# A change to a kernel

A Trainium2 kernel in raw Bass. Each change is traced through the code before it is run; then its result is given, and at the end why.

## The inputs

From the reference program:

~~~python
D_MODEL = 1024
BATCH = 1
SEQ = 256
DEPTH = 1
MEM_LEN = 256
BLOCK = 128
WINDOW = 128
EPS = 1e-6
DA_HEADS = 8
DA_HEAD_DIM = 64
DA_V_DIM = 2 * DA_HEAD_DIM
WA_HEADS = 16
WA_KV_HEADS = 4
WA_HEAD_DIM = 64
XA_HEADS = 4
XA_HEAD_DIM = 256
N_BRANCH = 3
DA_QK_W = DA_HEADS * 2 * DA_HEAD_DIM
DA_V_W = DA_HEADS * DA_V_DIM
WA_Q_W = WA_HEADS * WA_HEAD_DIM
WA_KV_W = WA_KV_HEADS * WA_HEAD_DIM
XA_W = XA_HEADS * XA_HEAD_DIM
GATE_W = N_BRANCH * D_MODEL
IN_WIDTHS = (DA_QK_W, DA_QK_W, DA_V_W, WA_Q_W, WA_KV_W, WA_KV_W, XA_W, GATE_W)
IN_W = sum(IN_WIDTHS)
N_EXPERTS = 16
EC_FACTOR = 2
D_EXPERT = 2048
LAMBDA_STD = 0.1
DEPTH_2 = 2
N_MIXERS = 2
HEAD_DIM = 64
N_HEADS = D_MODEL // HEAD_DIM
MIX_WIDTH = N_HEADS * HEAD_DIM
N_KV_A = max(1, N_HEADS // 8)
N_KV_B = max(1, N_HEADS // 4)
MOBA_BLOCK = 256
MOBA_TOPK = 3
MOBA_Q_CHUNK = 16
ROPE_THETA = 10000.0
NORM_EPS = 1e-5
NEG = -1e30
N_LAYERS_A = (DEPTH_2 + 1) // 2
N_LAYERS_B = DEPTH_2 // 2
DEPTH_3 = 2
D_FF = 2816
def setup_inputs(seed=0):
    out = dict(first_inputs(seed))
    for name, value in second_inputs(seed + 1).items():
        if name != "x":
            out[name + "_2"] = value
    for name, value in third_inputs(seed + 2).items():
        if name != "x":
            out[name + "_3"] = value
    return out
def setup_inputs(seed=0):
    import zlib
    import numpy as np
    out = dict(_drawn_inputs(seed))
    spreads = {}
    factors = {'mem_norm_g': 2.672, 'da_lambda_k2': 4.067}
    for name, (base, spread) in spreads.items():
        noise = np.random.default_rng([zlib.crc32(name.encode()), seed]).standard_normal(out[name].shape)
        drawn = base * np.exp(spread * noise) if base else spread * noise
        out[name] = __import__('jax').numpy.asarray(drawn.astype(out[name].dtype))
    for name, factor in factors.items():
        out[name] = (out[name] * factor).astype(out[name].dtype)
    return out
~~~

## The kernel

This version passes the check below. Parts that the changes do not touch are left out, as marked.

~~~python
from contextlib import ExitStack
import numpy as np
import concourse.bass as bass
from concourse import mybir
F32 = mybir.dt.float32
FR = mybir.dt.float32r
ALU = mybir.AluOpType
ACT = mybir.ActivationFunctionType
AX = mybir.AxisListType
P = 128
T = 256
D = 1024
# ... lines 13 to 23 left out
for _n, _c in (("attn_norm_g", 8), ("mem_norm_g", 8), ("ffn_norm_g", 8), ("final_norm_g", 8), ("norm_g_2", 16),
# ... lines 25 to 93 left out
class Count:
    def __init__(self, sem):
        self.sem, self.n, self.at, self.dry = sem, 0, {}, True
    def inc(self, *names):
# ... lines 98 to 100 left out
        return self.sem, 1
    def mark(self, name):
        assert self.at.setdefault(name, self.n) == self.n, name
    def val(self, name):
        return self, self.at.get(name, 0) if self.dry else self.at[name]
class Landed:
    def __init__(self, sem):
        self.sem, self.n = sem, 0
    def one(self):
        self.n += 16
        return self.sem, 16
class Met:
    def __init__(self):
        self.seen = {}
    def new(self, *marks):
        for count, v in marks:
            if v > self.seen.get(count, 0):
                self.seen[count] = v
                yield count.sem, v
# ... lines 120 to 129 left out
    def next(self):
        self.i += 1
        return self.ids[(self.i - 1) % len(self.ids)]
class Load:
    def __init__(self, parts, n=0):
        self.parts, self.n, self.slot, self.value, self.pair = parts, n, None, None, None
        self.before, self.pair_before = [], None
# ... lines 137 to 145 left out
def run(g):
    for _ in g:
        pass
# ... lines 149 to 165 left out
class Program:
    def __init__(self, nc, A, out, ctx):
        self.A, self.out = A, out
        def sb(name, cols):
            return ctx.enter_context(nc.sbuf_tensor(name, [P, cols], F32))
        def sem(name):
            return ctx.enter_context(nc.semaphore(name))
# ... lines 173 to 181 left out
        self.xw, self.ptw, self.tw = self.U_(41, 3), self.U_(44, 1), self.U_(45, 2)
        self.late = self.U_(40, 3)
        self.ps = ctx.enter_context(nc.psum_tensor("ps", [P, 8, 512], F32))
        self.pe, self.act = Count(sem("tensor_wrote")), Count(sem("scalar_wrote"))
        self.dve, self.pool = Count(sem("vector_wrote")), Count(sem("gpsimd_wrote"))
# ... lines 187 to 192 stand in the diff
        self.stored = sem("output_stored")
        self.WH, self.WL = [self.R_(u, 2) for u in (0, 4, 8, 12, 12, 18)], [self.R_(u, 2) for u in (2, 6, 10, 14, 16, 20)]
        self.XP = (self.R_(8, 2), self.R_(10, 2))
        sm = self.sm
        self.SINK, self.NSINK = sm[:, 0:32], sm[:, 288:320]
        self.LAM = sm[:, 32:288].rearrange("p (a b) -> p a b", a=4)
        self.LV = sm[:, 320:328]
        self.ST = sm[:, 384:512].rearrange("p (r c) -> p r c", r=4)
        self.RSTD, self.SM2 = sm[:, 512:768], sm[:, 768:1024]
        self.CB = self.cst[:, NFIRST:NFIRST + BIG]
        self.IDN = self.C("ident")
# ... lines 204 to 209 stand in the diff
            i += 1
        assert u + n <= PARTS[i + 1]
        return tensors[i][:, (u - PARTS[i]) * U:(u + n - PARTS[i]) * U]
    def U_(self, u, n):
# ... lines 214 to 216 left out
    def B(self, i, n=1):
        return self.U_(12 + 2 * i, 2 * n)
# ... lines 219 to 224 left out
    def V(self, name, i=0):
        o = VEC[name][0] + i
        return self.vec[:, o:o + 1]
    def bank(self, name):
        return self.ps[:, self.where.get(name, 0), :]
    def plan(self):
        A = self.A
        self.loads, self.at = [], {}
        slots, rows = list(range(4)), lambda src: src.rearrange("(k p) n -> p k n", p=P)
        count, pairs, in_unit, in_pair, ring, landed = [0], [0], {}, {}, [0, 1], {}
        def add(parts, n=0):
            load, q = Load(parts, n), len(self.loads)
            load.slot = slots[count[0] % len(slots)]
            count[0] += 1
            unit, size = PLACES[load.slot]
            units = range(unit, unit + size, 2)
            load.before = sorted({in_unit[u] for u in units if u in in_unit})
            in_unit.update((u, q) for u in units)
            landed[load.slot] = landed.get(load.slot, 0) + 16 * len(parts)
            load.value = (self.landed[load.slot], landed[load.slot])
            if n:
                load.pair = ring[pairs[0] % len(ring)]
                pairs[0] += 1
                load.pair_before = in_pair.get(load.pair)
                in_pair[load.pair] = q
            self.loads.append(load)
# ... lines 251 to 277 left out
        columns("daq", W1, 0, 1024)
# ... lines 279 to 294 left out
        for x in range(16):
# ... lines 296 to 310 left out
            else:
                for j in range(2):
                    add([(lambda s: s, A["w_exp_down"][x, 8 * j * P:8 * (j + 1) * P, :].rearrange("(p r) n -> p (r n)", r=8))])
                continue
# ... lines 315 to 368 left out
    def slot_opens(self, slot):
        unit = PLACES[slot][0]
# ... lines 371 to 382 left out
    def base(self, q):
        return self.U_(*PLACES[self.loads[q].slot])
    def pair_w(self, q):
        load = self.loads[q]
        return self.WH[load.pair][:, 0:load.n], self.WL[load.pair][:, 0:load.n]
    def pair_free(self, q, h):
        before = self.loads[q].pair_before
        at = self.at
        stage = {at["ffn00.in"] + 2: "final2", at["ffn00.in"] + 3: "final2"}
        if q in (at["qa0"], at["k0"]):
            return [self.pe.val(("raw", self.expert_last[4 * self.loads[q].pair]))]
        if q in stage:
            return self.over(stage[q])
        if self.loads[q].pair == 5:
            return [self.pe.val(("used", self.x3_readers[q], 1))]
        if q == at["o0"]:
            return [self.dve.val(("final1", "o", 7))]
        if 0 <= q - at["rwkv.o"] < 4:
            return [[self.pe.val(("used", before, h))], [self.pe.val(("ps", "W2", 1, 1))], [self.pe.val("chunks"), self.pool.val("vb0")],
                    [self.pe.val("chunks")]][q - at["rwkv.o"]]
        if q in (at["sgu.out"] + 6, at["sgu.out"] + 7):
            return [self.pe.val(("ps", "mix", 7)), self.dve.val(("mix", 7))]
        return [self.pe.val(("used", before, h))] if before is not None else []
    def over(self, stage):
        return [c.val(("over", stage)) for c in (self.pe, self.act, self.dve, self.pool)]
    def end(self, count, stage):
        count.mark(("over", stage))
    def halves(self, name):
# ... lines 411 to 417 stand in the diff
                for w in S.new(self.dve.val("lam_sums")):
                    e.wait_ge(*w)
                e.dma_start(self.WR, A["w_router"].rearrange("(k p) n -> p k n", p=P)).then_inc(*self.router_in.one())
            for b in load.before:
                if self.loads[b].n:
                    for w in S.new(self.act.val(("hi", b, 1)), self.dve.val(("lo", b, 1))):
# ... lines 424 to 427 left out
            if not load.before and load.slot >= 4:
                for w in S.new(*self.slot_opens(load.slot)):
                    e.wait_ge(*w)
            if q == self.at["rwkv.o"] + 1:
                for w in S.new(self.pe.val(("ps", "Gt", 5, 1, 1))):
# ... lines 433 to 438 stand in the diff
            elif q == 3:
                e.dma_start(self.sm[:, 0:16], A["wa_sink"].partition_broadcast(P)).then_inc(*self.rest_in.one())
                e.dma_start(self.sm[:, 16:32], A["sinks_a_2"].partition_broadcast(P)).then_inc(*self.rest_in.one())
                for i, n in enumerate(("da_lambda_q1", "da_lambda_k1", "da_lambda_q2", "da_lambda_k2")):
                    e.dma_start(self.LAM[:, i, :], A[n].partition_broadcast(P)).then_inc(*self.rest_in.one())
                for c in (slice(NFIRST, TABLES.start), slice(TABLES.stop, NCONST)):
                    e.dma_start(self.cst[:, c], A["consts"][:, c]).then_inc(*self.rest_in.one())
            elif q == self.at["qb0"]:
                for w in S.new(self.pe.val(("ps", "moe15", 3))):
                    e.wait_ge(*w)
                e.dma_start(self.cst[:, TABLES], A["consts"][:, TABLES]).then_inc(*self.tables_in.one())
# ... lines 450 to 456 left out
    def a_ahead(self, e, q):
        for i in (q, q + 1):
            if i < self.a_next or i >= len(self.loads) or not self.loads[i].n:
                continue
            self.a_next = i + 1
            for h in range(2):
                self.a_hi(e, i, h)
# ... lines 464 to 470 stand in the diff
        for i in range(self.a_next - 1, q):
            self.a_ahead(e, i)
# ... lines 473 to 479 stand in the diff
    def v_upto(self, e, q):
        for i in range(self.v_next - 1, q):
            self.v_ahead(e, i)
    def v_ahead(self, e, q):
        for i in (q, q + 1):
            if i < self.v_next or i >= len(self.loads) or not self.loads[i].n:
                continue
# ... lines 487 to 536 left out
    def t_proj(self, e, name, n, x, ready, ring, freed, in_last=None):
        for c in range(n):
            yield from self.t_fm(e, name, c, self.at[name] + c, x, ready, ring, freed, in_last if c == n - 1 else None)
# ... lines 540 to 654 left out
    def v_bound(self, e, name, banks, old, scale, rows, rows_landed, pair, ahead=None):
# ... lines 656 to 668 left out
        def scaled(tt):
# ... lines 670 to 676 left out
            for f in range(2):
# ... lines 678 to 680 left out
                e.scalar_tensor_tensor(out=X[:, tt, c], in0=X[:, tt, c], scalar=mv[:, 0:1], in1=g[:, c], op0=ALU.subtract,
                                       op1=ALU.mult).then_inc(*dve.inc(n("gained", f)))
# ... lines 683 to 686 left out
                for w in self.Vw.new(dve.val(n("gained", f)), dve.val(n("rstd"))):
# ... lines 688 to 737 left out
    def a_copy_rows(self, dst):
        def evacuate(e, name, load):
            for c, tt, v in self.halves_of(load):
# ... lines 741 to 755 left out
    def by_dve(self, name):
        return lambda c: [(self.dve, ("out", name, c))]
    def t_rms(self, e, name, tmp, ring, fs=range(8), first=True, last=True):
        if first:
            self.rms_free = self.take(ring.next(), name, (self.act, (name, "sd")))
        for n, f in enumerate(fs):
            added = self.pool.val((name, "sum")) if f < 2 and name != "n1" else self.act.val((name, "sq", f // 2))
# ... lines 763 to 768 left out
    def g_sum(self, e, name, tmp, j, last=False):
        to, v = F(tmp)[:, 0:2, :], F(tmp)[:, 2 * j:2 * j + 2, :]
        for w in self.Gw.new(self.act.val((name, "sq", 0)), self.act.val((name, "sq", j)), *([self.pool.val((name, "sum", self.summed))] if self.summed else [])):
# ... lines 772 to 774 left out
    def a_square(self, e, name, src, tmp, j, ready):
        for w in self.Aw.new(*ready):
            e.wait_ge(*w)
        v = slice(2 * j, 2 * j + 2)
        e.activation(F(tmp)[:, v, :], F(src)[:, v, :], ACT.Square).then_inc(*self.act.inc((name, "sq", j)))
    def a_squares_of(self, name, src, tmp, ready=()):
        def evacuate(e, proj, c):
            if c:
                self.a_square(e, name, src, tmp, c - 1, [self.dve.val(("out", proj, c - 1)), *ready])
# ... lines 784 to 797 left out
    def v_normed(self, e, name, src, dst, gain, pair=None, dst_ready=()):
        for f in range(10):
            if f < 8:
                for w in self.Vw.new(self.dve.val((name, "rstd")), *dst_ready):
                    e.wait_ge(*w)
                e.scalar_tensor_tensor(out=F(dst)[:, f, :], in0=F(src)[:, f, :], scalar=self.V(*gain(f)), in1=self.RSTD,
# ... lines 804 to 811 left out
    def a_split(self, e, name, src, pair, ready, fs=range(8), scale=1.0):
# ... lines 813 to 816 left out
    def v_split(self, e, name, src, pair, fs=range(8), scale=1.0):
        for f in fs:
            for w in self.Vw.new(self.act.val((name, "h", f))):
                e.wait_ge(*w)
            hi, lo, s = f_(F(pair[0])[:, f, :]), F(pair[1])[:, f, :], F(src)[:, f, :]
            done = self.dve.inc((name, "l", f))
            if scale == 1.0:
                e.tensor_tensor(lo, s, hi, ALU.subtract).then_inc(*done)
            else:
                e.scalar_tensor_tensor(out=lo, in0=s, scalar=scale, in1=hi, op0=ALU.mult, op1=ALU.subtract).then_inc(*done)
    def t_to_tm(self, e, name, src, ring, ready, act_alone=False):
# ... lines 828 to 850 left out
    def t_to_fm(self, e, name, src, ring, ready, freed, js=range(4)):
# ... lines 852 to 1039 left out
    def mix_places(self):
        B, R = self.B, self.R
# ... lines 1042 to 1044 left out
        self.daq, self.dak, self.dav, self.waq, self.mk, self.mv, self.xaq = B(3), B(4), B(5), B(6), B(9), B(8), B(1)
        self.wak, self.wav = F(B(7)[:, 0:512], 2), tm(B(7)[:, 1024:1536])
        self.odt, self.merged = B(0), B(5)
        self.xg = both(self.pr(5, 6), F)
        self.op, self.xp2, self.mgp = self.pr(3, 4), self.pr(6, 0), (self.R_(18, 2), self.R_(44, 2))
        self.NLAM, self.SUBG = self.LV[:, 5:6], self.LV[:, 6:7]
# ... lines 1051 to 1060 stand in the diff
            e.wait_ge(*w)
        next(dak)
        self.t_rms(e, "mem", self.B(9), KB, (0, 1))
        run(dak)
        run(self.t_rows(e, "dav", H, self.halves("n1"), KB, self.rows_by(act, "dav")))
# ... lines 1066 to 1078 left out
        def dense_a():
            yield from self.t_proj(e, "mk", 4, mp, self.halves("mem"), DB, self.by_act("mk"))
            yield from self.t_rows(e, "mv", mp, self.halves("mem"), DB, self.rows_by(act, "mv"))
            yield from self.t_proj(e, "waq", 4, H, self.halves("n1"), DB, self.by_act("waq"))
            yield from self.t_proj(e, "wak", 1, H, self.halves("n1"), DB, self.by_act("wak"))
            yield from self.t_proj_tm(e, "wav", 256, H, self.halves("n1"), DB, self.by_act("wav"))
            yield from self.t_proj(e, "xaq", 4, H, self.halves("n1"), DB, self.by_act("xaq"))
        weave(self.t_attention(e, "da", 8, self.score_pair(lambda i: F(self.daq)[:, i, :], lambda i: F(self.dak)[:, i, :]),
                               1, da_values, da_scores), dense_a(), 26, 37)
        self.end(self.pe, "wa_in")
        def dense_b():
            yield from self.t_rows(e, "gate0", H, self.halves("n1"), DB, self.rows_by(act, "gate0"))
            for js in ((0, 1), (2, 3)):
                self.t_to_fm(e, "oda", tm(self.odt), DB, [self.dve.val("oda")],
                             lambda j: [(act, ("oda", "h", 2 * j)), (self.dve, ("oda", "l", 2 * j))], js)
                yield
            yield from self.t_rows(e, "da_o", both(self.op, F), self.halves("oda"), DB, self.rows_by(self.dve, "da_o"))
            yield from self.t_rows(e, "gate1", H, self.halves("n1"), DB, self.rows_by(act, "gate1"))
# ... lines 1097 to 1117 left out
        def dense_c():
            yield from self.t_rows(e, "gate2", H, self.halves("n1"), DB, self.rows_by(act, "gate2"))
            yield from self.t_rows(e, "wa_o", both(self.op, F), self.halves("wa"), DB, self.rows_by(self.dve, "wa_o"))
# ... lines 1121 to 1125 left out
        for n, step in enumerate(self.t_rows(e, "xa_o", both(self.xp2, F), self.halves("xa"), DB, self.rows_by(self.dve, "xa_o"))):
# ... lines 1127 to 1129 left out
        OUT = Ring(0, 1, 2, 3)
        self.t_fm_two(e, "out", self.at["out"], both(self.mgp, F), self.halves("merged"), OUT, self.by_dve("out"), lambda: merged(1))
        for c in range(2, 4):
            run(self.t_fm(e, "out", c, self.at["out"] + c, both(self.mgp, F), self.halves("merged"), OUT, self.by_dve("out"),
                          (lambda: self.t_rms(e, "ffn", self.CB, Ring(4), (0, 1), last=False)) if c == 3 else None))
# ... lines 1135 to 1149 stand in the diff
        self.a_upto(e, 1)
        daq, dak = self.a_proj(e, "daq", 4), self.a_proj(e, "dak", 4, self.a_copy(F(self.dak)))
        for step in range(7):
            next(daq)
            if step in (2, 4, 6):
                self.a_normed(e, "n1", self.B(8), self.XP, {2: (0, 1, 2), 4: (3, 4, 5), 6: (6, 7)}[step])
        for w in self.Aw.new(self.rest_all, self.dve.val("lam_sums")):
            e.wait_ge(*w)
        e.activation(self.LV[:, 2:4], self.LV[:, 0:2], ACT.Exp).then_inc(*act.inc("lam_exp"))
        for j in range(4):
            self.a_square(e, "mem", self.B(0), self.B(9), j, [self.pe.val(("ps", "n1"))])
        self.a_sqrt_table(e)
        run(daq)
        for c in range(4):
            next(dak)
            if c == 0:
                for w in self.Aw.new(self.dve.val(("out", "daq", 3))):
# ... lines 1167 to 1171 left out
        run(self.a_proj(e, "dav", 4, self.a_copy_rows(tm(self.dav))))
# ... lines 1173 to 1197 left out
        def gate(dst, ready=()):
            def evacuate(e, name, load):
                for c, tt, v in self.halves_of(load):
# ... lines 1201 to 1239 left out
        run(self.a_proj(e, "xa_o", 4))
# ... lines 1241 to 1243 left out
        merged_hi((2, 3))
        run(self.a_proj(e, "out", 4, self.a_squares_of("ffn", self.x, self.CB)))
        self.end(act, "mix")
    def v_mix(self, e):
# ... lines 1248 to 1267 stand in the diff
        def q_out(e, name, c):
            for w in self.Vw.new(self.pe.val(("ps", name, c)), dve.val(("n1", "rstd"))):
                e.wait_ge(*w)
            e.scalar_tensor_tensor(out=F(self.daq)[:, 2 * c:2 * c + 2, :], in0=it(self.bank((name, c))), scalar=0.125,
                                   in1=self.RSTD.unsqueeze(1).broadcast_to((P, 2, T)), op0=ALU.mult, op1=ALU.mult).then_inc(*dve.inc(("out", name, c)))
            for step in range(4 if c < 2 else 2 if c == 2 else 0):
                next(n1, None)
        daq, dak = self.v_proj(e, "daq", 4, q_out), self.v_proj(e, "dak", 4)
        for step in range(5):
            next(daq)
        for w in self.Vw.new(self.rest_all):
# ... lines 1279 to 1286 left out
        run(daq)
# ... lines 1288 to 1293 left out
        e.tensor_scalar(LV[:, 6:7], self.V("da_subln_g"), 1.0 - LAM_INIT, None, ALU.mult).then_inc(*dve.inc("subg"))
# ... lines 1295 to 1297 left out
        mem = self.v_normed(e, "mem", self.B(0), self.B(8), lambda f: ("mem_norm_g", f), self.pr(6, 7),
                            [self.act.val(("n1", "h", 7)), dve.val(("n1", "l", 7))])
# ... lines 1300 to 1305 left out
        run(mem)
        run(self.v_proj(e, "dav", 4))
# ... lines 1308 to 1330 left out
        def oda_split(js):
            for j in js:
                hi, lo = (F(v)[:, 2 * j:2 * j + 2, :] for v in self.op)
                for w in self.Vw.new(self.act.val(("oda", "h", 2 * j))):
                    e.wait_ge(*w)
                e.scalar_tensor_tensor(out=lo, in0=it(self.bank(("oda", j))), scalar=self.SUBG, in1=f_(hi), op0=ALU.mult,
                                       op1=ALU.subtract).then_inc(*dve.inc(("oda", "l", 2 * j), ("oda", "l", 2 * j + 1)))
        def branch(G, gate, add):
            def evacuate(e, name, load):
                for c, tt, v in self.halves_of(load):
# ... lines 1341 to 1345 left out
                for c, tt, v in self.halves_of(load) if add else ():
# ... lines 1347 to 1376 left out
        def merged_lo(js):
            for j in js:
                hi, lo = (F(v)[:, 2 * j:2 * j + 2, :] for v in self.mgp)
                for w in self.Vw.new(self.act.val(("merged", "h", 2 * j))):
                    e.wait_ge(*w)
                e.scalar_tensor_tensor(out=lo, in0=it(self.bank(("merged", j))), scalar=0.5, in1=f_(hi), op0=ALU.mult,
# ... lines 1383 to 1387 left out
        run(xa_o)
# ... lines 1389 to 1392 left out
        def gained(e, name, c):
            residual(e, name, c)
            for f in (2 * c, 2 * c + 1):
                for w in self.Vw.new(dve.val(("out", name, c))):
                    e.wait_ge(*w)
                e.tensor_scalar(F(self.h2)[:, f, :], F(self.x)[:, f, :], self.V("ffn_norm_g", f), None, ALU.mult).then_inc(*dve.inc(("ffn", "o", f)))
        run(self.v_proj(e, "out", 4, gained))
        self.end(dve, "mix")
    def v_residual(self, X):
        def evacuate(e, name, c):
            d = X[:, 2 * c:2 * c + 2, :]
            for w in self.Vw.new(self.pe.val(("ps", name, c))):
                e.wait_ge(*w)
            e.tensor_tensor(d, it(self.bank((name, c))), d, ALU.add).then_inc(*self.dve.inc(("out", name, c)))
        return evacuate
    def g_mix(self, e):
        for w in self.Gw.new(self.first_all):
            e.wait_ge(*w)
        for j in range(1, 4):
            self.g_sum(e, "mem", self.B(9), j, j == 3)
        for stage in ("da_in", "wa_in", "xa_in"):
            self.end(self.pool, stage)
        self.end(self.pool, "xo_in")
        self.end(self.pool, "merged")
        for j in range(1, 3):
# ... lines 1418 to 1420 left out
        B, SM2 = self.B, self.SM2
# ... lines 1422 to 1434 left out
    def t_moe(self, e):
# ... lines 1436 to 1440 left out
        for r in range(2):
            for j in range(4):
# ... lines 1443 to 1445 left out
                for w in self.Tw.new(*free, dve.val(("ffn", "o", k)), (self.router_in, 16)):
# ... lines 1447 to 1495 left out
        for x in range(16):
# ... lines 1497 to 1501 left out
            for i in range(8 // rows):
                for bb in (ba, bu):
                    for r in range(rows):
                        k = rows * i + r
                        for j in range(4):
                            for w in self.Tw.new(self.loads[q].value, dve.val(("xe", x // 4, 0)) if k < 4 else act.val(("xe", x // 4, 1)), *free):
                                e.wait_ge(*w)
                            t = e.matmul(ps[32 * j:32 * j + 32, bb, :], XE[:, k, c:c + 32], k_(self.base(q), rows)[:, r, 512 * j:512 * j + 512],
# ... lines 1510 to 1524 left out
            for i in range(4 if x in (0, 15) else 8):
                for w in self.Tw.new(*free, dve.val(("moe prod", x))):
                    e.wait_ge(*w)
                if x in (0, 15):
                    t = e.transpose(ps[:, b, i * P:(i + 1) * P], S1[:, i:i + 4 * P - 3:4], self.IDN)
                    continue
# ... lines 1531 to 1538 left out
            for j in range(loads):
                for r in range(rows):
                    for c in range(2):
                        o = 64 * c + 32 * (r % 2)
                        for w in self.Tw.new((self.row_in[r], 16) if q == self.tail else self.loads[q].value, dve.val(("prodT", x)), *free):
                            e.wait_ge(*w)
                        at = 32 * (loads * r + j)
                        t = e.matmul(ps[o:o + 32, b, :], self.AT_[x % 2][:, at:at + 32],
                                     k_(self.base(q), rows)[:, r, 512 * c:512 * c + 512], start=j == 0 and r < 2, stop=j == loads - 1 and r >= rows - 2)
# ... lines 1548 to 1562 left out
    def a_moe(self, e):
        pe, act = self.pe, self.act
        self.a_sqrt_table(e)
        self.a_square(e, "ffn", self.x, self.CB, 3, [self.dve.val(("out", "out", 3))])
# ... lines 1567 to 1699 left out
    def a_gained_hi(self, e, name, src, hi, gain, j, ready):
        for f in (2 * j, 2 * j + 1):
            for w in self.Aw.new(*ready):
                e.wait_ge(*w)
            e.activation(hi[:, f, :], F(src)[:, f, :], ACT.Copy, scale=gain(f)).then_inc(*self.act.inc((name, "h", f)))
    def v_gained_lo(self, e, name, src, lo, gain, j):
        hi = self.H3[0] if name == "final2" else self.H[0]
        for f in (2 * j, 2 * j + 1):
            for w in self.Vw.new(self.act.val((name, "h", f))):
                e.wait_ge(*w)
            e.scalar_tensor_tensor(out=lo[:, f, :], in0=F(src)[:, f, :], scalar=gain(f), in1=f_(hi[:, f, :]), op0=ALU.mult,
# ... lines 1711 to 1737 left out
    def t_second(self, e):
        DB, OB, RB = Ring(0, 1), Ring(6, 7), Ring(4, 5)
# ... lines 1740 to 1749 left out
        def first_chunk(name, q, ready):
            wp, b = both(self.pair_w(q), k_), DB.next()
# ... lines 1752 to 1761 left out
        for l in range(2):
            nkv, n = (2, 4)[l], "%d" % l
            kd, vt, norm = self.kd(nkv), self.vt(nkv), "norm2" + n
            ready, by_q = self.halves(norm), self.by_act("q" + n)
# ... lines 1766 to 1768 left out
            else:
                run(self.t_fm(e, "q" + n, 0, self.at["qa" + n], H, ready, DB, by_q,
                              lambda: self.t_rms(e, norm, self.B(9), Ring(7), (0, 1, 6, 7))))
            run(self.t_proj(e, "k" + n, 1, H, ready, DB, self.by_act("k" + n)))
            rope("q" + n, F(self.qb), 0, ("out", "q" + n, 0), [])
            run(self.t_fm(e, "q" + n, 1, self.at["qb" + n], H, ready, DB, by_q))
# ... lines 1775 to 1778 left out
            run(self.t_proj_tm(e, "v" + n, 64 * nkv, H, ready, DB, self.by_act("v" + n)))
# ... lines 1780 to 1783 left out
            def dense_z():
                yield from self.t_fm(e, "q" + n, 2, self.q_load(n, 2), H, ready, DB, by_q)
                yield
                yield from self.t_fm(e, "q" + n, 3, self.q_load(n, 3), H, ready, DB, by_q)
# ... lines 1788 to 1791 left out
                yield from self.t_proj(e, "z" + n, 4, H, ready, DB, lambda c: [(dve, ("scaled", "z" + n, c))])
# ... lines 1793 to 1798 left out
            run(self.t_proj(e, "o" + n, 4, both(self.zp, F), self.halves("gated" + n), Ring(0, 1, 3, 4), self.by_dve("o" + n)))
            self.end(self.pe, "layer" + n)
    def a_second(self, e):
        act, dve = self.act, self.dve
        for j in (0, 2, 1, 3):
            self.a_gained_hi(e, "norm20", self.x, self.H[0], lambda f: self.G20[:, f:f + 1], j, [dve.val(("out", "moe15", j)), act.val("w20")])
# ... lines 1805 to 1808 left out
        for j in range(4):
            self.a_square(e, "final1", self.x, self.B(0), j, [])
        for l in range(2):
# ... lines 1812 to 1862 left out
            after, hi = ("final2", self.H3[0]) if l else ("norm21", self.H[0])
            gain = (lambda f: self.V("final_g_2", f)) if l else (lambda f: self.V("norm_g_2", 8 + f))
            def gained(c):
                self.a_gained_hi(e, after, self.x2, hi, gain, c, [dve.val(("out", "o" + n, c))])
                self.a_square(e, after, self.x2, self.B(9), c, [])
            def chunk(e, name, c):
                if c:
                    gained(c - 1)
                if c == 3:
                    self.a_ahead(e, self.at["ffn00.in"] if l else self.at["qa1"])
            run(self.a_proj(e, "o" + n, 4, chunk))
            self.end(act, "layer" + n)
            gained(3)
            self.a_sqrt_table(e)
        self.end(act, "final2")
    def v_second(self, e):
# ... lines 1879 to 1892 left out
        for l in range(2):
# ... lines 1894 to 1899 left out
            for w in self.Vw.new(dve.val((norm, "rstd")), (self.tables_in, 16)):
# ... lines 1901 to 1918 left out
            def own_norm():
                if l == 0:
# ... lines 1921 to 1923 left out
                    for f in range(8):
                        for w in self.Vw.new(dve.val(("final1", "rstd"))):
                            e.wait_ge(*w)
                        e.scalar_tensor_tensor(out=F(self.x2)[:, f, :], in0=F(self.x)[:, f, :], scalar=self.V("final_norm_g", f), in1=self.SM2,
# ... lines 1928 to 1992 left out
            gain = (lambda f: self.V("final_g_2", f)) if l else (lambda f: self.V("norm_g_2", 8 + f))
            residual = self.v_residual(F(self.x2))
            def gained(c):
                self.v_gained_lo(e, after, self.x2, lo, gain, c)
                for f in (2 * c, 2 * c + 1) if l else ():
                    e.tensor_scalar(F(self.B(6))[:, f, :], F(self.x2)[:, f, :], gain(f), None, ALU.mult).then_inc(*dve.inc((after, "u", f)))
            def chunk(e, name, c):
                if c:
                    gained(c - 1)
# ... lines 2002 to 2004 left out
            run(self.v_proj(e, "o" + n, 4, chunk))
            self.end(dve, "layer" + n)
            gained(3)
        self.end(dve, "final2")
    def third_places(self):
        B, sm = self.B, self.sm
# ... lines 2011 to 2039 left out
    def a_ffn(self, e, name):
        act = self.act
        self.end(act, name + ".in")
        q, o, hi = self.at[name + ".in"], self.at[name + ".out"], F(self.ffn_pair[0], 22)
        def rounded(c):
            for w in self.Aw.new(self.pe.val(("ps", name, "t", c)), *self.over(name + ".in")):
                e.wait_ge(*w)
            e.activation(hi[:, 2 * c:2 * c + 2, :], it(self.bank((name, "t", c))), ACT.Copy).then_inc(*act.inc((name, "h", c)))
# ... lines 2048 to 2061 left out
    def v_ffn(self, e, name):
        dve = self.dve
        self.end(dve, name + ".in")
        q, o, hi, lo = self.at[name + ".in"], self.at[name + ".out"], F(self.ffn_pair[0], 22), F(self.ffn_pair[1], 22)
        def rest(c):
# ... lines 2067 to 2069 left out
            e.tensor_tensor(lo[:, v, :], it(self.bank((name, "t", c))), f_(hi[:, v, :]), ALU.subtract).then_inc(*dve.inc((name, "l", c)))
# ... lines 2071 to 2089 left out
    def t_third(self, e):
# ... lines 2091 to 2098 left out
        final2 = self.halves("final2")
# ... lines 2100 to 2157 left out
    def g_rest(self, e):
        A, pool = self.A, self.pool
# ... lines 2160 to 2164 left out
        def rows(u, i):
            e.dma_start(self.U_(u, 2), A["ln_rows"][i].partition_broadcast(P)).then_inc(*self.rows_in.one())
# ... lines 2167 to 2178 left out
        e.dma_start(self.U_(30, 2), A["b_in_v"].partition_broadcast(P)).then_inc(*self.side[0].one())
        rows(28, 0)
        past("ffn00.in", "sgu_in")
        e.dma_start(self.U_(26, 2), A["sgu_ln_g_3"].partition_broadcast(P)).then_inc(*self.side[0].one())
        e.dma_start(self.U_(28, 2), A["sgu_ln_b_3"].partition_broadcast(P)).then_inc(*self.side[0].one())
        rows(44, 1)
        past("sgu_v")
        e.dma_start(self.U_(8, 2), A["spT"]).then_inc(*self.side[1].one())
        e.dma_start(self.U_(10, 2), A["b_sp"].partition_broadcast(P)).then_inc(*self.side[1].one())
# ... lines 2188 to 2197 left out
        e.dma_start(self.late[:, 0:sum(CT[n] for n in LATE)], A["consts2"]).then_inc(*self.late_in.one())
# ... lines 2199 to 2238 left out
    def a_sgu(self, e):
# ... lines 2240 to 2250 left out
        def gelu(e, name, c):
            for i in range(2):
                for w in self.Aw.new(self.pe.val(("ps", name, c))):
                    e.wait_ge(*w)
                e.activation(self.u[:, 2 * c + i, :], it(self.bank((name, c)))[:, i, :], ACT.Gelu,
                             bias=self.V("sgu_b_in_3", 2 * c + i)).then_inc(*act.inc(*([("gelu_u", c)] if i else [])))
# ... lines 2257 to 2352 left out
        U_, B = self.U_, self.B
# ... lines 2354 to 2418 left out
    def t_rwkv(self, e):
# ... lines 2420 to 2435 left out
        for j in range(4):
            banks = [(b + 1 + 2 * j + n) % 8 for n in range(2)]
            free = [w for n in range(2) for w in self.take(banks[n], ("wa"[n], j), (act, ("wa"[n], j)))]
            for i in range(2):
                f = 2 * j + i
                for n in range(2):
                    for w in self.Tw.new(*free, act.val("z2"), self.loads[q2].value):
# ... lines 2443 to 2447 left out
        def by_head(name, weights, src, freed, ready, ring=FB):
# ... lines 2449 to 2456 left out
        gr = self.t_proj(e, "rwkv.r", 4, both(self.XP, F), self.halves("x0"), FB, self.by_act("rwkv.r"))
        next(gr)
        next(gr)
        by_head("ksq", sel, BV, (act, "knorm_sqrt"), [act.val("ksq"), (self.late_in, 16)])
# ... lines 2461 to 2470 left out
        run(gr)
        pe.mark("r_done")
        gw = k_(self.base(g1)[:, 0:1280])
        for name, c, n in (("z3", 0, P), ("z4", P, 32)):
            b = FB.next()
            free = self.take(b, name, (act, name))
            for k in range(8):
                for w in self.Tw.new(*free, dve.val(("x5", "o", 7)), self.loads[g1].value):
# ... lines 2479 to 2481 left out
        v_halves = self.t_proj_tm(e, "rwkv.v", 1024, both(self.XV, F), self.halves("x2"), Ring(7), self.by_act("rwkv.v"))
        next(v_halves)
        gv = self.base(g2)
        def gate(tt, banks):
            for c, b in banks:
                cc = slice(c * 512, c * 512 + 512)
                free = self.take(b, ("g", tt, c), (act, ("g", tt, c)))
                for w in self.Tw.new(*free, act.val("z4"), self.loads[g2].value):
# ... lines 2490 to 2547 left out
        for lev in range(1, 6):
# ... lines 2549 to 2560 left out
            elif lev == 4:
                run(v_halves)
# ... lines 2563 to 2653 left out
        ready, base = self.bound_ready("gated"), self.at["rwkv.o"]
        for tt in range(2):
# ... lines 2656 to 2664 left out
            for c in range(2):
                q = base + 2 * c
# ... lines 2667 to 2680 left out
    def a_rwkv(self, e):
# ... lines 2682 to 2685 left out
        def rounded(name, src, hi, ready):
            for f in range(8):
                for w in self.Aw.new(dve.val((name, "o", f)), *ready):
                    e.wait_ge(*w)
                e.activation(F(hi)[:, f, :], F(src)[:, f, :], ACT.Copy).then_inc(*act.inc((name, "h", f)))
# ... lines 2691 to 2694 left out
        def k_out(c):
            for i in range(2):
                for w in self.Aw.new(pe.val(("ps", "rwkv.k", c))):
                    e.wait_ge(*w)
                e.activation(F(KK)[:, 2 * c + i, :], self.bank(("rwkv.k", c))[:, i * T:(i + 1) * T], ACT.Copy,
                             scale=self.V("rwkv_k_k_3", 2 * c + i)).then_inc(*act.inc(("kk0", 2 * c + i)))
            out("rwkv.k", c, K_)
        def sigmoids(n, dst):
            for j in range(4):
                for i in range(2):
                    for w in self.Aw.new(pe.val(("ps", n, j))):
                        e.wait_ge(*w)
                    e.activation(F(dst)[:, 2 * j + i, :], self.bank((n, j))[:, i * T:(i + 1) * T], ACT.Sigmoid,
                                 bias=self.V("rwkv_%s0_3" % n, 2 * j + i)).then_inc(*act.inc(*([(n, j)] if i else [])))
# ... lines 2709 to 2739 left out
        for f in range(8):
# ... lines 2741 to 2743 left out
            e.activation(d, d, ACT.Copy, scale=self.V("rwkv_k_a_3", f)).then_inc(*act.inc(("ka", f)))
# ... lines 2745 to 2845 left out
    def v_rwkv(self, e):
# ... lines 2847 to 2858 left out
        def mixed(name, m, f, dst, ready):
            for w in self.Vw.new(dve.val(("shifted", f // 4)), *ready):
                e.wait_ge(*w)
            e.scalar_tensor_tensor(out=F(dst)[:, f, :], in0=XX[:, f, :], scalar=self.V("rwkv_mu_3", 8 * m + f), in1=X[:, f, :],
                                   op0=ALU.mult, op1=ALU.add).then_inc(*dve.inc((name, "o", f)))
        def rest(name, f, src, pair, ready=()):
# ... lines 2865 to 2891 left out
        for w in self.Vw.new((self.late_in, 16)):
# ... lines 2893 to 2962 left out
        masked("N", "ml0", self.T_, "N", [pe.val("r_done"), pe.val(("ps", "z4")), act.val(("hi", v0, 1)), dve.val(("lo", v0, 1))])
# ... lines 2964 to 3105 left out
    def g_rwkv(self, e):
        A, pe, act, dve, pool = self.A, self.pe, self.act, self.dve, self.pool
        m3 = lambda v: v.rearrange("p (a s) -> p a s", s=64)
        for w in self.Gw.new(pe.val("bv_free")):
            e.wait_ge(*w)
        e.dma_start(self.gg, A["rwkv_gn_g_3"].partition_broadcast(P)).then_inc(*self.side[1].one())
        e.dma_start(self.gb, A["rwkv_gn_b_3"].partition_broadcast(P)).then_inc(*self.side[1].one())
        VG, row = tm(self.rkk), lambda v: v.unsqueeze(1).broadcast_to((P, 2, 1024))
        each = lambda v: v.unsqueeze(2).broadcast_to((P, 32, 64))
        for w in self.Gw.new(pe.val(("ps", "bonus_rows")), dve.val("v_centred")):
            e.wait_ge(*w)
        e.tensor_tensor(m3(self.rkk), m3(self.VV), each(self.vmean), ALU.add).then_inc(*pool.inc("vb0"))
        for w in self.Gw.new(pool.val("vb0"), dve.val(("bonus", 1))):
            e.wait_ge(*w)
        e.tensor_tensor(m3(self.rkk), m3(self.rkk), each(self.bonus), ALU.mult).then_inc(*pool.inc("vb1"))
        for w in self.Gw.new(pool.val("vb1"), (self.side[1], 64)):
            e.wait_ge(*w)
        e.tensor_tensor(VG, VG, row(self.gb), ALU.add).then_inc(*pool.inc("vb"))
        for tt in range(2):
            v, g = VG[:, tt, :], tm(self.G_)[:, tt, :]
            for w in self.Gw.new(pool.val("vb"), act.val(("g", tt, 1))):
                e.wait_ge(*w)
            e.tensor_tensor(v, v, g, ALU.mult).then_inc(*pool.inc(("vg", tt)))
            for w in self.Gw.new(pool.val(("vg", tt))):
                e.wait_ge(*w)
            e.tensor_tensor(g, g, self.gg, ALU.mult).then_inc(*pool.inc(("gg", tt)))
# ... lines 3132 to 3138 stand in the diff
        self.summed = None
        self.bank_free = [()] * 8
        self.mix_places()
        self.third_places()
        self.sgu_places()
# ... lines 3144 to 3151 left out
    def scalar(self, e):
        A = self.A
        e.dma_start(self.vec[:, :], A["vecs"]).then_inc(*self.first_in.one())
        e.dma_start(self.cst[:, 0:NFIRST], A["consts"][:, 0:NFIRST]).then_inc(*self.first_in.one())
# ... lines 3156 to 3180 left out
def kernel(**inputs):
    import concourse.bacc as _bacc
    from concourse.bass_utils import run_bass_kernel_spmd as _run
    I = {n: np.asarray(a) for n, a in inputs.items()}
    nc = _bacc.Bacc("TRN2", target_bir_lowering=False, num_devices=1)
    arrays, A = {}, {}
# ... lines 3187 to 3189 left out
        A[name] = nc.dram_tensor("in_" + name, a.shape, mybir.dt.from_np(a.dtype), kind="ExternalInput").ap()
# ... lines 3191 to 3195 left out
        I[n] = np.concatenate([by_head(a[..., :1024], nkv, -1), a[..., 1024:z], by_head(a[..., z:], nkv, -1)], axis=-1)
# ... lines 3197 to 3199 left out
    give("xT", fmaj(I["x"]))
# ... lines 3201 to 3224 left out
~~~

## The check

Each version is built for the chip and then run in the instruction-level simulator with its race detector on. The run must end, and the outputs must be finite and agree with the reference within bounds. A version can fail by a data race, a semaphore race, a deadlock, NaN or inf, wrong values, a read of memory that it has not written, or a refusal by the build. The simulator fills memory that was never written with NaN and refuses most reads of bytes that still belong to an earlier tile. The race detector takes semaphore waits and drains, with what follows from them, as order. Queue order serves between TensorE's matmuls and transposes, except in the row-tile case below; on another engine it does not order a compute instruction's write after an earlier compute instruction's read, whatever the distance. It also counts as data races, when nothing orders them, two engines on one PSUM bank and 32-partition quadrant, reads included; two matmuls from different row tiles of one tiling mode into one bank and quadrant; and two Pool instructions in which different Q7 cores both read or both write the same 16 partitions, the cores being counted from each operand's start partition. A wait on an engine's compute instruction covers its earlier compute instructions. Most reads of SBUF or PSUM bytes last written under another tensor's name are refused, padding included.

## Change 1, to the kernel above

~~~diff
--- before.py
+++ after.py
@@ -187,6 +187,7 @@
         self.landed = [Landed(sem("slot%d_landed" % i)) for i in range(NSLOT)]
         self.first_in, self.rest_in = Landed(sem("first_inputs_landed")), Landed(sem("rest_inputs_landed"))
         self.side = Landed(sem("side_landed")), Landed(sem("side2_landed"))
+        self.x_half_in, self.w_half_in = Landed(sem("first_half_of_x_landed")), Landed(sem("first_half_of_weights_landed"))
         self.router_in, self.tables_in = Landed(sem("router_landed")), Landed(sem("second_tables_landed"))
         self.late_in, self.rows_in = Landed(sem("late_landed")), Landed(sem("norm_rows_landed"))
         self.row_in = [Landed(sem("last_row%d_landed" % r)) for r in range(4)]
@@ -204,6 +205,7 @@
         self.where = {}
         self.plan()
         self.first_all, self.rest_all = (self.first_in, 48), (self.rest_in, 16 * 9)
+        self.tables_all, self.half_all = (self.first_in, 32), ((self.x_half_in, 16), (self.w_half_in, 16))
     def units_of(self, tensors, u, n):
         i = 0
         while u >= PARTS[i + 1]:
@@ -411,7 +413,10 @@
         return lambda k: (self.act.val((name, "h", k)), self.dve.val((name, "l", k)))
     def sync(self, e):
         S, A = Met(), self.A
-        e.dma_start(self.B(2), A["xT"]).then_inc(*self.first_in.one())
+        e.dma_start(self.B(2)[:, 0:1024], A["xT"][:, 0:1024]).then_inc(*self.x_half_in.one())
+        (view, src), place = self.loads[0].parts[0], self.base(0)
+        e.dma_start(view(place)[:, 0:4, :], src[:, 0:4, :]).then_inc(*self.w_half_in.one())
+        e.dma_start(self.B(2)[:, 1024:2048], A["xT"][:, 1024:2048]).then_inc(*self.first_in.one())
         for q in self.order:
             load = self.loads[q]
             if q == self.at["out"]:
@@ -433,6 +438,9 @@
                     e.wait_ge(*w)
             base = self.base(q)
             for r, (view, src) in enumerate(load.parts):
+                if q == 0:
+                    e.dma_start(view(base)[:, 4:8, :], src[:, 4:8, :]).then_inc(*self.landed[load.slot].one())
+                    continue
                 e.dma_start(view(base), src).then_inc(*(self.row_in[r] if q == self.tail else self.landed[load.slot]).one())
             if q == 1:
                 e.dma_start(self.B(0), A["memT"]).then_inc(*self.rest_in.one())
@@ -464,7 +472,7 @@
     def a_hi(self, e, i, h):
         load, step = self.loads[i], self.loads[i].n // 2
         c = slice(h * step, h * step + step)
-        for w in self.Aw.new(load.value, *self.pair_free(i, h)):
+        for w in self.Aw.new(self.half_all[1] if i == 0 and h == 0 else load.value, *self.pair_free(i, h)):
             e.wait_ge(*w)
         e.activation(self.WH[load.pair][:, c], self.base(i)[:, c], ACT.Copy).then_inc(*self.act.inc(("hi", i, h)))
     def a_upto(self, e, q):
@@ -473,7 +481,7 @@
     def v_lo(self, e, i, h):
         load, step = self.loads[i], self.loads[i].n // 2
         c = slice(h * step, h * step + step)
-        for w in self.Vw.new(load.value, self.act.val(("hi", i, h))):
+        for w in self.Vw.new(self.half_all[1] if i == 0 and h == 0 else load.value, self.act.val(("hi", i, h))):
             e.wait_ge(*w)
         e.tensor_tensor(self.WL[load.pair][:, c], self.base(i)[:, c], f_(self.WH[load.pair][:, c]),
                         ALU.subtract).then_inc(*self.dve.inc(("lo", i, h)))
@@ -1051,10 +1059,13 @@
     def t_mix(self, e):
         DB, KB, OB = Ring(0, 1), Ring(2, 3, 4, 5, 6, 7, 0, 1), Ring(6, 7)
         H, mp, act = self.H, self.mp, self.act
+        daq = self.t_proj(e, "daq", 4, self.xg, self.halves("xg"), DB, self.by_dve("daq"))
+        next(daq)
+        next(daq)
         for w in self.Tw.new(self.first_all):
             e.wait_ge(*w)
         self.t_rms(e, "n1", self.B(9), KB)
-        run(self.t_proj(e, "daq", 4, self.xg, self.halves("xg"), DB, self.by_dve("daq")))
+        run(daq)
         dak = self.t_proj(e, "dak", 4, H, self.halves("n1"), KB, self.by_act("dak"))
         next(dak)
         for w in self.Tw.new(self.rest_all):
@@ -1135,15 +1146,16 @@
         self.end(self.pe, "mix")
     def a_mix(self, e):
         act = self.act
-        for j in range(4):
-            self.a_square(e, "n1", self.x, self.B(9), j, [self.first_all])
-        gained = lambda j: self.a_gained_hi(e, "xg", self.x, self.xg[0], lambda f: self.V("attn_norm_g", f), j, [])
+        gained = lambda j: self.a_gained_hi(e, "xg", self.x, self.xg[0], lambda f: self.V("attn_norm_g", f), j,
+                                            [self.tables_all, self.half_all[0]] if j < 2 else [self.first_all])
         gained(0)
         self.a_hi(e, 0, 0)
         gained(1)
+        gained(2)
         self.a_hi(e, 0, 1)
-        gained(2)
         gained(3)
+        for j in range(4):
+            self.a_square(e, "n1", self.x, self.B(9), j, [self.first_all])
         self.a_sqrt_table(e)
         self.a_sd(e, "n1", 1e-6)
         self.a_next = 1
@@ -1248,20 +1260,18 @@
         dve, LV, LAM = self.dve, self.LV, self.LAM
         for eps, column in self.EPS.items():
             e.memset(column, eps).then_inc(*dve.inc(*(["eps"] if eps == 64e-5 else [])))
-        for w in self.Vw.new(self.first_all):
-            e.wait_ge(*w)
         def gained_lo(j):
             for f in (2 * j, 2 * j + 1):
-                for w in self.Vw.new(self.act.val(("xg", "h", f))):
+                for w in self.Vw.new(*([self.tables_all, self.half_all[0]] if j < 2 else [self.first_all]), self.act.val(("xg", "h", f))):
                     e.wait_ge(*w)
                 e.scalar_tensor_tensor(out=self.xg[1][:, f, :], in0=F(self.x)[:, f, :], scalar=self.V("attn_norm_g", f), in1=f_(self.xg[0][:, f, :]),
                                        op0=ALU.mult, op1=ALU.subtract).then_inc(*dve.inc(("xg", "l", f)))
         gained_lo(0)
         self.v_lo(e, 0, 0)
         gained_lo(1)
+        gained_lo(2)
         self.v_lo(e, 0, 1)
         self.v_next = 1
-        gained_lo(2)
         gained_lo(3)
         self.v_rstd(e, "n1")
         n1 = self.v_normed(e, "n1", self.x, self.B(8), lambda f: ("attn_norm_g", f), self.XP)
@@ -3132,7 +3142,7 @@
     def begin(self, dry):
         for count in (self.pe, self.act, self.dve, self.pool):
             count.n, count.dry = 0, dry
-        for landed in (*self.landed, *self.row_in, *self.side, self.first_in, self.rest_in, self.late_in, self.rows_in, self.router_in, self.tables_in):
+        for landed in (*self.landed, *self.row_in, *self.side, self.first_in, self.rest_in, self.late_in, self.rows_in, self.router_in, self.tables_in, self.x_half_in, self.w_half_in):
             landed.n = 0
         self.Tw, self.Aw, self.Vw, self.Gw = Met(), Met(), Met(), Met()
         self.a_next = self.v_next = 0
~~~

### Trace

1. The hunks, in order.
 - `__init__`: two new semaphores, `x_half_in` and `w_half_in`; new marks `tables_all = (first_in, 32)` and `half_all`, 16 on each new semaphore.
 - `sync`: the xT load becomes two halves of `B(2)`, columns 0:1024 on `x_half_in` and 1024:2048 on `first_in`. Between them goes k 0:4 of load 0, on `w_half_in`.
 - `sync` loop: q == 0 loads only k 4:8, on the slot's landed semaphore.
 - `a_hi` and `v_lo`: load 0, half 0 waits on `w_half_in`.
 - `t_mix`: two steps of `daq` move ahead of the `first_all` wait and the n1 rms.
 - `a_mix`: `gained` comes before the squares, with earlier waits for j < 2; `gained(2)` moves before `a_hi(0,1)`.
 - `v_mix`: the `first_all` wait goes, with matching waits in `gained_lo`; `gained_lo(2)` moves.
 - `begin`: the new counters are reset.

2. Weight halves. Each `a_hi` step is `n // 2` columns. With eight k-blocks in load 0, half 0 holds k 0:4 and half 1 holds k 4:8. Half 0 waits for `(w_half_in, 16)`, the DMA that writes k 0:4. Half 1 waits for `load.value`. In `plan` that value is 16 times the number of parts, and the q == 0 branch posts one `one()` per part, so the value is still reached. The exact `view` of load 0 is in omitted lines, but the 4:8 slice fits eight k-blocks. Closed by the matching indices.

3. Reuse of the slot. Could a later DMA overwrite load 0 while its first half is still landing? The later load waits for `act.val(("hi", b, 1))` and `dve.val(("lo", b, 1))`. Each engine has done half 0 before half 1, and half 0 was gated by `w_half_in`. A wait on an engine's compute instruction covers its earlier compute instructions, so this closes.

4. x halves. `F(self.x)[:, f, :]` is 256 columns per f. For j = 0, 1, f runs 0..3, columns 0:1024, gated by `half_all[0]`. For j = 2, 3, f is 4..7, columns 1024:2048, gated by `first_all` at 48. The later squares and the normed n1 read on ACT and DVE follow both waits on their own engine. Does 48 still mean everything? The increments on `first_in` are x second half 16, `vecs` 16, `consts` 16: total 48, all of them. Closed.

5. Matmuls ahead of the rms. `t_proj` for `daq` reads `xg` and the split weight pair. It waits on `self.halves("xg")`, made by `gained` and `gained_lo`. It needs no constant from `cst`. The rms reduction, which needs one, remains after `first_all`. DB gives banks 0 and 1 and KB starts at bank 2, so the rms bank is separate.

6. Could this deadlock? `a_upto(e, 1)`, which rounds load 1, stands after `a_sd(e, "n1", ...)` in ACT order, and the sd needs the n1 matmuls. If two `next(daq)` calls reached chunk 1, TensorE would wait for `("lo", 1, 0)`, which needs `("hi", 1, 0)`, and the two engines would block. The body of `t_fm` is left out. `dense_a` covers 4 + 4 + 4 + 1 + 1 + 4 = 18 loads and is woven with the count 37, which fits about two yields per load. By that reading two calls cover chunk 0 only, whose inputs ACT makes before the squares. The printed lines do not show a cycle.

7. DVE order. `gained_lo(0)`, `v_lo(0,0)`, `gained_lo(1)`, `gained_lo(2)`, `v_lo(0,1)`, `gained_lo(3)` each wait on ACT's result. ACT's order is the same: gained 0, hi 0, gained 1, gained 2, hi 1, gained 3. Neither waits on TensorE there. `v_rstd` follows, and its sd needs squares whose own listed wait is `first_all`, behind ACT's earlier wait for `half_all[0]`. Closed.

8. The new mark `tables_all = (self.first_in, 32)`. Its intended producers are in `scalar`: `e.dma_start(self.vec[:, :], A["vecs"]).then_inc(*self.first_in.one())` and the `cst` load on `first_in`. Is 32 reached only by those two? `sync` also has `e.dma_start(self.B(2)[:, 1024:2048], ...).then_inc(*self.first_in.one())`. Three DMAs thus add 16 each to one semaphore, from two issuing queues, with no wait among them.

9. Possible ways to 32: vecs + consts; x second half + vecs; x second half + consts. The third counts none of the `vecs` increments. Mixtures also work, such as 12 + 10 + 10 from single engine completions, and can leave part of `vec` unlanded. The Trainium skill, on DMA semaphores, says only the full count tells that all data landed, and that two DMAs in flight sharing a semaphore can fill each other's count. It also says that DMA completion is not FIFO per issuing engine.

10. Does another wait repair this? For j < 2 the other mark is `half_all[0]`, which is `x_half_in` at 16. It orders the first x half only and says nothing about the SP queue's second x half or ACT's tables. Before ACT's `gained(0)` no `first_all` wait stands any longer, since the squares that carried it moved below. So `scale=gain(f)`, a read of `self.V("attn_norm_g", f)` in `vec`, has only the ambiguous 32 above it.

11. DVE meets the same thing: its first read of `attn_norm_g` waits for `tables_all`, `half_all[0]` and `("xg", "h", f)`. The last follows ACT's wait for the same ambiguous count, so it gives no order after the `vecs` DMA. The former `first_all` wait at 48, which had no such ambiguity, is gone.

12. Weighing. The layout, the weight halves and the bank use close; the deadlock question rests on omitted lines and leans to safe. The certain fault is the wait for 32 on a semaphore with three unordered increments of 16: different increments can meet it on any schedule. The unordered read of `vec` is its consequence and comes one instruction later, so the wait itself should be met first. The forecast is a semaphore race at `tables_all`, with a data race on `vec` as the alternative report.

Verdict before the run: it fails with a semaphore race (chance of passing: 5 in 100).

### Result

The version failed with a semaphore race.

~~~text
SemaphoreRace: Activation (I-13943) waits for semaphore $122 first_inputs_landed >= 32, which can be met by Activation (I-13940) (incremented it to 16), Activation (I-13941) (incremented it to 32) and also by Activation (I-13941) (incremented it to 32), SP (I-19899) (incremented it to 48): on hardware the wait may pass after either.
~~~

## Trying a fix

Steps 8, 9 and 12 found this fault: Activation I-13943 waits for `first_inputs_landed` >= 32, where I-13940 and I-13941 are likely the table loads and SP I-19899 the second x half. That half needs its own semaphore and a wait at its readers.

~~~diff
--- before.py
+++ after.py
@@ -189,4 +189,5 @@
         self.side = Landed(sem("side_landed")), Landed(sem("side2_landed"))
         self.x_half_in, self.w_half_in = Landed(sem("first_half_of_x_landed")), Landed(sem("first_half_of_weights_landed"))
+        self.x_rest_in = Landed(sem("second_half_of_x_landed"))
         self.router_in, self.tables_in = Landed(sem("router_landed")), Landed(sem("second_tables_landed"))
         self.late_in, self.rows_in = Landed(sem("late_landed")), Landed(sem("norm_rows_landed"))
@@ -205,5 +206,5 @@
         self.where = {}
         self.plan()
-        self.first_all, self.rest_all = (self.first_in, 48), (self.rest_in, 16 * 9)
+        self.first_all, self.rest_all = (self.first_in, 32), (self.rest_in, 16 * 9)
         self.tables_all, self.half_all = (self.first_in, 32), ((self.x_half_in, 16), (self.w_half_in, 16))
     def units_of(self, tensors, u, n):
@@ -417,5 +418,5 @@
         (view, src), place = self.loads[0].parts[0], self.base(0)
         e.dma_start(view(place)[:, 0:4, :], src[:, 0:4, :]).then_inc(*self.w_half_in.one())
-        e.dma_start(self.B(2)[:, 1024:2048], A["xT"][:, 1024:2048]).then_inc(*self.first_in.one())
+        e.dma_start(self.B(2)[:, 1024:2048], A["xT"][:, 1024:2048]).then_inc(*self.x_rest_in.one())
         for q in self.order:
             load = self.loads[q]
@@ -1148,5 +1149,5 @@
         act = self.act
         gained = lambda j: self.a_gained_hi(e, "xg", self.x, self.xg[0], lambda f: self.V("attn_norm_g", f), j,
-                                            [self.tables_all, self.half_all[0]] if j < 2 else [self.first_all])
+                                            [self.tables_all, self.half_all[0]] if j < 2 else [self.first_all, (self.x_rest_in, 16)])
         gained(0)
         self.a_hi(e, 0, 0)
@@ -1263,5 +1264,5 @@
         def gained_lo(j):
             for f in (2 * j, 2 * j + 1):
-                for w in self.Vw.new(*([self.tables_all, self.half_all[0]] if j < 2 else [self.first_all]), self.act.val(("xg", "h", f))):
+                for w in self.Vw.new(*([self.tables_all, self.half_all[0]] if j < 2 else [self.first_all, (self.x_rest_in, 16)]), self.act.val(("xg", "h", f))):
                     e.wait_ge(*w)
                 e.scalar_tensor_tensor(out=self.xg[1][:, f, :], in0=F(self.x)[:, f, :], scalar=self.V("attn_norm_g", f), in1=f_(self.xg[0][:, f, :]),
@@ -3143,5 +3144,5 @@
         for count in (self.pe, self.act, self.dve, self.pool):
             count.n, count.dry = 0, dry
-        for landed in (*self.landed, *self.row_in, *self.side, self.first_in, self.rest_in, self.late_in, self.rows_in, self.router_in, self.tables_in, self.x_half_in, self.w_half_in):
+        for landed in (*self.landed, *self.row_in, *self.side, self.first_in, self.rest_in, self.late_in, self.rows_in, self.router_in, self.tables_in, self.x_half_in, self.w_half_in, self.x_rest_in):
             landed.n = 0
         self.Tw, self.Aw, self.Vw, self.Gw = Met(), Met(), Met(), Met()
~~~

With only `vecs` and the first constants left on `first_in`, 32 is its full count. ACT and DVE wait for the second x half in j = 2, before the squares and `v_normed`; TensorE reads `xg` behind their marks. The new risks are one more semaphore and a left-out reader that relied on 48. The two early `next(daq)` calls could still hide a deadlock, but likely cover chunk 0 only. A pass is the likelier result. Chance of passing: 87 in 100.

The patched version passed the check.

The run confirms the cure in the check; the patched version was not run on a chip. It keeps the split loads, the early waits and the early `next(daq)` calls. `first_all` and `tables_all` are now the same mark, so the printed waits for `first_all` in `t_mix` and `g_mix` no longer cover the second x half themselves. The run shows no deadlock, but not the number of yields per load, a guess at left-out lines.

## Why change 1 failed

A wait for part of a DMA semaphore's total is sound only if no unordered increment can stand in for those it counts. The message reports a case of this rule, and the Trainium skill on DMA semaphores supports it. Before the change `first_all` waited for 48, the full total, so no such choice existed. A chip could read stale gains in `gained(0)` (not run).

The trace in hindsight. The forecast before the run was right. Steps 8 and 9 decided it, and they hold; steps 10 and 11 show rightly that neither `half_all[0]` nor ACT's result restores the order.

Step 6 rests on the left-out body of `t_fm` and a guess of two yields per load; step 5 also relies on that body, and step 2 on the left-out `view`. The patched version keeps the DMA of the first weight half and the two early `next(daq)` calls. It passed, which settles those doubts for the check, though not the number of yields. The data race on `vec` in step 12 was not reported; the patch removes its cause too.

To carry over. When a change waits for part of a semaphore's total, list every increment of it, from any queue or engine. An increment that the wait does not count is safe if it is ordered after the wait, or after the increments that the wait counts; where the wait counts DMA increments, as here, one ordered after neither can stand in for them.
